# A change to a kernel

A Trainium2 kernel in raw Bass. Each change is traced through the code before it is run; then its result is given, and at the end why.

## The inputs

From the reference program:

~~~python
D_MODEL = 1024
BATCH = 1
SEQ = 256
DEPTH = 4
N_MIXERS = 3
N_A = (DEPTH + 2) // 3
N_B = (DEPTH + 1) // 3
N_C = DEPTH // 3
N_HEADS = 16
HEAD_DIM = D_MODEL // N_HEADS
D_FF = ((8 * D_MODEL // 3 + 127) // 128) * 128
ROPE_THETA = 500000.0
ROT_DIM = HEAD_DIM // 4
Q_BLOCK = 128
EPS = 1e-6
NEG = -1e30
MOBA_BLOCK = 256
MOBA_TOPK = 3
MOBA_Q_CHUNK = 32
MLA_Q_RANK = 384
MLA_KV_RANK = 256
MLA_NOPE = 64
MLA_ROPE = 32
MLA_V = 64
MLA_IN = MLA_Q_RANK + MLA_KV_RANK + MLA_ROPE
DEPTH_2 = 2
H_A = 4
DH_A = 64
W_A = H_A * 2 * DH_A
ROPE_THETA_2 = 10000.0
H_B = 8
N_B_2 = 64
W_B = H_B * N_B_2
R_W = 64
R_A = 64
R_G = 160
RWKV_LN_EPS = 64e-5
H_C = 4
DK_C = 128
DV_C = 128
W_C = H_C * DK_C
HGRN_CHUNK = 32
D_FF_2 = 2816
N_MOD = 9
P_A = 3 * W_A
P_B = 3 * W_B + R_W + R_A + R_G
P_C = 4 * W_C
P_G = 3 * D_MODEL
P_TOTAL = P_A + P_B + P_C + P_G
_drawn_inputs = setup_inputs
def setup_inputs(seed=0):
    out = dict(first_inputs(seed))
    for name, value in second_inputs(seed + 1).items():
        if name != "x":
            out[name + "_2"] = value
    return out
def setup_inputs(seed=0):
    import zlib
    import numpy as np
    out = dict(_drawn_inputs(seed))
    spreads = {}
    factors = {'norm_ffn1': 3.247,
     'norm_ffn2': 3.848,
     'mla_q_norm': 8.0,
     'mla_kv_norm': 8.0,
     'final_norm': 2.759,
     'norm_w_2': 6.021,
     'qk_norm_w_2': 22.105,
     'lambda_qk_2': 5.908,
     'subln_w_2': 200.0,
     'rwkv_w2_2': 4.087,
     'rwkv_a0_2': 8.0,
     'rwkv_k_k_2': 200.0,
     'rwkv_k_a_2': 4.399,
     'rwkv_ln_w_2': 200.0,
     'rwkv_ln_b_2': 200.0,
     'hgrn_lower_bounds_2': 8.0,
     'hgrn_norm_w_2': 37.126}
    for name, (base, spread) in spreads.items():
        noise = np.random.default_rng([zlib.crc32(name.encode()), seed]).standard_normal(out[name].shape)
        drawn = base * np.exp(spread * noise) if base else spread * noise
        out[name] = __import__('jax').numpy.asarray(drawn.astype(out[name].dtype))
    for name, factor in factors.items():
        out[name] = (out[name] * factor).astype(out[name].dtype)
    return out
~~~

## The kernel

This version passes the check below. Parts that the changes do not touch are left out, as marked.

~~~python
import math
from contextlib import ExitStack
import numpy as np
import concourse.bass as bass
from concourse import mybir
F32 = mybir.dt.float32
F32R = mybir.dt.float32r
I32 = mybir.dt.int32
ALU = mybir.AluOpType
ACT = mybir.ActivationFunctionType
AX = mybir.AxisListType
P = 128
D = 1024
KC = D // P
SEQ = 256
NT = SEQ // P
DEPTH = 4
DEPTH_2 = 2
EPS = 1e-6
NEG = -1e30
D_FF = 2816
FFB = 256
FF_STEPS = D_FF // FFB
N_HEADS = 16
DH = 64
# ... lines 26 to 29 left out
MLA_QH = MLA_NOPE + MLA_ROPE
# ... lines 31 to 44 left out
BC = W_B // P
# ... lines 46 to 57 left out
MOD_ROWS = N_MOD * KC
VEC_ROWS = [VEC_1_ROWS, VEC_2_ROWS, VEC_2_ROWS, MOD_ROWS, MOD_ROWS]
DMA = 16
def rounded(ap):
    return ap.bitcast(F32R)
class Step:
# ... lines 64 to 68 left out
    def half(self, per, add=0):
        fixed = per * (self.s // 2) + add
        return fixed if self.j is None else fixed + self.j * per
    def plus(self, k):
        return Step(self.s + k, self.j)
# ... lines 74 to 78 left out
        self.sem, self.first, self.order = sem, {}, []
# ... lines 80 to 89 left out
class Counts:
    def __init__(self):
        self.load = 0
        self.ffn = 0
        self.even = 0
        self.odd = 0
        self.norm = 0
# ... lines 97 to 102 stand in the diff
        self.sb = 0
        self.lin = 0
# ... lines 105 to 110 left out
        self.scaled = 0
# ... lines 112 to 114 left out
        self.entries = 0
# ... lines 116 to 133 left out
def program(nc, A, out):
    ctx = ExitStack()
    with ctx:
        def sb(name, shape, dt=F32):
            return ctx.enter_context(nc.sbuf_tensor(name, shape, dt))
        def sem(name):
            return ctx.enter_context(nc.semaphore(name))
        bank = [ctx.enter_context(nc.psum_tensor(f"bank{i}", [P, 512], F32)) for i in range(8)]
        proj_ps = bank[0:2]
        turn_ps = bank[2]
        down_ps = bank[3:7]
# ... lines 145 to 150 left out
        xT = sb_whole("xT", [P, KC, SEQ])
# ... lines 152 to 183 left out
        x_lo = sb("x_lo", [P, KC, SEQ])
        x_hi_parts = [sb(f"x_hi{i}", [P, BC, SEQ]) for i in range(2)]
# ... lines 186 to 210 left out
        gains = vec[:, 0, 0:96].rearrange("p (n c) -> p n c", c=KC)
# ... lines 212 to 255 left out
        modcol = sb("modcol", [P, DEPTH_2, MOD_ROWS])
        modA = sb("modA", [P, DEPTH_2, 3, KC])
# ... lines 258 to 263 left out
        pair_x_hi_parts = [wproj_hi[i][:, PAIR_COLS:KC * 512].rearrange("p (c s) -> p c s", s=SEQ) for i in range(2)]
# ... lines 265 to 329 left out
        proj_done = sem("proj_done")
# ... lines 331 to 336 left out
        x_split, act_split = sem("x_split"), sem("act_split")
        ff_silu, ff_act = sem("ff_silu"), sem("ff_act")
        ff_turn, ff_copied, ff_down = sem("ff_turn"), sem("ff_copied"), sem("ff_down")
        nm_sq, nm_scaled = sem("nm_sq"), sem("nm_scaled")
        rstd_ready = sem("rstd_ready")
        tr_even, tr_odd = sem("tr_even"), sem("tr_odd")
        ev_even, ev_odd = sem("ev_even"), sem("ev_odd")
        hid_ready = sem("hid_ready")
        x_turned, x_full, x_rounded = sem("x_turned"), sem("x_full"), sem("x_rounded")
        ff_half = sem("ff_half")
        rest_read = sem("rest_read")
        masks_ready = sem("masks_ready")
        trig_ang, trig_ready = sem("trig_ang"), sem("trig_ready")
        at_ev, at_prep = sem("at_ev"), sem("at_prep")
# ... lines 351 to 357 left out
        vec_in, vec_turned, vec_ready = sem("vec_in"), sem("vec_turned"), sem("vec_ready")
# ... lines 359 to 364 left out
        columns_ready, rows_made, rows_taken = sem("columns_ready"), sem("rows_made"), sem("rows_taken")
# ... lines 366 to 371 left out
        rw_v = Events(sem("rwkv_vector"), ("kk_sq", 1), ("rk", 1), ("expo", 1), ("scaled", 1),
# ... lines 373 to 379 left out
        inv_copied = Events(sem("inverse_copied"), ("copy", 4 * (LV - 1)))
# ... lines 381 to 415 left out
        def shift_places(b, half):
            if b < 3:
# ... lines 418 to 423 stand in the diff
            nc.gpsimd.memset(ident[:, :], 0.0)
            nc.gpsimd.memset(vec_row[:], 0.0)
# ... lines 426 to 495 left out
            def mod_part(i):
                first, last = i * MOD_TILES, (i + 1) * MOD_TILES
                pool.wait_ge(ff_act, 2 * FF_STEPS * i + 4)
# ... lines 499 to 566 left out
        def _(sp):
# ... lines 568 to 571 left out
            def ffn(gate, up, down, lead, after=None, small=None, pairs=None):
                def columns(f, w, d, gate=gate, up=up, dst=None, behind_ffn=True):
                    if dst is None:
                        if behind_ffn:
                            sp.wait_ge(rest_read, d.n(1, -1))
                        else:
                            room(w)
                        dst = wproj[w.odd][:, :]
                    dst = dst.rearrange("p (c n) -> p c n", c=KC)
                    for half in range(2):
                        rows = slice(half * BC, (half + 1) * BC)
                        for k, src in enumerate((gate, up)):
                            sp.dma_start(dst[:, rows, k * FFB:(k + 1) * FFB],
                                         src.rearrange("(c p) n -> p c n", p=P)[:, rows, bass.ds(f.n(FFB), FFB)]
                                         ).then_inc(f_in[d.odd][half], DMA)
                def rows(f, d):
                    if d.s >= 2:
                        sp.wait_ge(ff_down, d.n(1, -1))
                    sp.dma_start(wdown[d.odd][:], down.rearrange("(f c p) n -> f p c n", p=P, c=2)[
                        bass.ds(f.n(), 1)].rearrange("f p c n -> (f p) c n")).then_inc(d_in[d.odd], DMA)
                if lead:
                    columns(Step(0), Step(n.load), Step(n.ffn),
                            dst=early[1 - n.load % 2] if n.load else None, behind_ffn=False)
                def load(f, w, d):
                    columns(f.plus(1), w.plus(1), d.plus(1), behind_ffn=f.j is not None or f.s > 0 or not lead)
                    rows(f, d)
                    if small is not None and f.j is None and f.s == 0:
                        small()
                run_steps(sp, FF_STEPS - 1, 2, 0, lambda k, j:
                          load(Step(k, j), Step(n.load + k, j), Step(n.ffn + k, j)))
                if after is not None:
                    columns(Step(0), Step(n.load + FF_STEPS), Step(n.ffn + FF_STEPS), *after)
                if pairs is not None:
                    heads_in_halves(pairs, Step(0), Step(n.load + FF_STEPS))
                rows(Step(FF_STEPS - 1), Step(n.ffn + FF_STEPS - 1))
                n.load += FF_STEPS
                n.ffn += FF_STEPS
# ... lines 609 to 642 left out
            def linear(w, blocks):
                kc = w.shape[0] // P
                for lo, width in blocks:
# ... lines 646 to 649 left out
                    mid = kc // 2
# ... lines 651 to 676 left out
            def small_loads():
# ... lines 678 to 700 left out
                sp.dma_start(qkw[:].rearrange("p a b c -> p (a b c)"), A["qk_norm_w_2"].rearrange("a b c -> (a b c)").unsqueeze(0)
                              .broadcast_to([P, DEPTH_2 * 2 * DH_A])).then_inc(const_in, DMA)
                sp.dma_start(lqk[:].rearrange("p a b c -> p (a b c)"), A["lambda_qk_2"].rearrange("a b c -> (a b c)").unsqueeze(0)
                              .broadcast_to([P, DEPTH_2 * 4 * DH_A])).then_inc(const_in, DMA)
# ... lines 705 to 735 left out
        def _(pe):
# ... lines 737 to 753 left out
            def turned():
# ... lines 755 to 757 left out
            def turn_x(t, scaled):
                if scaled:
                    n.scaled += 1
                    pe.wait_ge(nm_scaled, n.scaled)
# ... lines 762 to 766 left out
                for h in range(2):
# ... lines 768 to 771 left out
                    last.then_inc(x_turned, 1)
            def x_here(t, half=1):
                pe.wait_ge(x_split, 4 * n.x + 2 * t + 1 + half)
                if t == NT - 1 and half == 1:
                    n.x += 1
            def project(w, t, lhsT, rhs, kc, dmas=2, mid=None, ps=None, entering=False):
# ... lines 778 to 786 left out
                last.then_inc(proj_done, 1)
            def split_product(ps, lhsT, rhs, first, final):
# ... lines 789 to 791 left out
                return nc.tensor.matmul(ps, rounded(a), rounded(b), start=False, stop=final, skip_group_check=True)
            def ffn(scaled, then=None, rows={}, besides=None, sums=MOD_COLS):
                def gate_up(st, w, t, mid=None, entering=False):
                    if st.s >= 1:
                        pe.wait_ge(ff_act, st.n(2, -1 + t))
                    lo, hi = (b[w.odd][:, :].rearrange("p (c n) -> p c n", c=KC) for b in (wproj_lo, wproj_hi))
                    toks = slice(t * P, (t + 1) * P)
                    x_part = {"hi": x_hi, "lo": lambda c: x_lo[:, c, :]}
# ... lines 800 to 811 stand in the diff
                        return last
# ... lines 813 to 832 stand in the diff
                    if st.s >= 1:
                        pe.wait_ge(ff_copied, st.n())
# ... lines 835 to 840 left out
                def down(st, first, final, rows=range(NT)):
                    pe.wait_ge(act_split, st.n(1, 1))
                    pe.wait_ge(rows_lo, st.n(1, 1))
                    for t in rows:
                        for c in range(2):
                            for h in range(2):
                                toks = slice((c * NT + t) * P, (c * NT + t + 1) * P)
# ... lines 848 to 905 left out
            def attend(kind, mid=None):
# ... lines 907 to 912 left out
                def load_at(k):
                    return Step(loads + k)
# ... lines 915 to 938 stand in the diff
                                                skip_group_check=True)
# ... lines 940 to 946 stand in the diff
                    w = load_at(k)
                    free_bank(k, t)
# ... lines 949 to 951 left out
                    for c in range(3):
                        nc.tensor.matmul(proj_ps[t][:, 0:192], xT[:, c, t * P:(t + 1) * P], wq[:, c, :],
                                         start=(c == 0), stop=(c == 2))
                def project_latents(k, t):
# ... lines 956 to 960 left out
                    last.then_inc(proj_done, 1)
# ... lines 962 to 1034 left out
                def out_chunks(t, chunks):
# ... lines 1036 to 1045 left out
                    if chunks[-1] == KC - 1:
                        last.then_inc(proj_done, 1)
# ... lines 1048 to 1457 left out
            def split_linear(l, b, x, w_x, kc, mid=None):
# ... lines 1459 to 1462 left out
                def products(t, of_x, of_w, start, stop):
                    for c in range(kc):
                        if t == 0 and c % (kc // 2) == 0:
                            half = c // (kc // 2)
                            if (of_x, of_w) == ("hi", "hi"):
                                pe.wait_ge(hy_hi, split_count(l, b) + 1 + half)
                            elif of_w == "lo":
                                pe.wait_ge(hy_lo, split_count(l, b) + 1 + half)
                        if t == 0 and w_x[of_x] is not None and (of_x, of_w) != ("hi", "lo") and c % (kc // len(w_x[of_x])) == 0:
                            pe.wait_ge(*w_x[of_x][c // (kc // len(w_x[of_x]))])
                        last = nc.tensor.matmul(proj_ps[t][:, :], rounded(x_of[of_x][:, c, t * P:(t + 1) * P]),
                                                rounded(w_of[of_w][:, c, :]), start=start and c == 0,
                                                stop=stop and c == kc - 1, skip_group_check=True)
                    return last
# ... lines 1477 to 1488 left out
            def hgrn(l):
# ... lines 1490 to 1507 left out
                for t in range(NT):
# ... lines 1509 to 1514 left out
                    last.then_inc(proj_done, 1)
# ... lines 1516 to 1521 left out
                for q in range(8):
                    c, toks = q // 2, slice((q % 2) * P, (q % 2 + 1) * P)
# ... lines 1524 to 1526 left out
                for i in range(n_lv):
# ... lines 1528 to 1532 left out
                    if i < len(LEVELS):
                        for q in range(8):
                            c, toks = q // 2, slice((q % 2) * P, (q % 2 + 1) * P)
# ... lines 1536 to 1596 left out
        def _(act):
            n = Counts()
            def square(t, final=False):
                if n.hidden == 0:
                    act.wait_ge(x_in, DMA)
                elif final:
                    act.wait_ge(final_ready, t + 1)
                else:
# ... lines 1605 to 1617 stand in the diff
                    act.wait_ge(f_in[f.odd][half], f.half(2 * DMA, 2 * DMA))
                    cols = slice(half * BC * 512, (half + 1) * BC * 512)
                    nc.scalar.copy(rounded(wproj_hi[w.odd][:, cols]), src[:, cols]).then_inc(cols_hi, 1)
            def round_pair(i, w, parts=range(2)):
                for half in parts:
                    act.wait_ge(pair_in[w.odd][half], i.half(3 * DMA, 3 * DMA))
                    cols = pair_half(half)
                    nc.scalar.copy(rounded(wproj_hi[w.odd][:, cols]), wproj[w.odd][:, cols]).then_inc(pair_hi, 1)
            def round_rows(f):
                act.wait_ge(d_in[f.odd], f.half(DMA, DMA))
                nc.scalar.copy(rounded(wdown_hi[f.odd][:]), wdown[f.odd][:]).then_inc(rows_rounded, 1)
            def copy_odd(kc, gain=None, bias=None, dst=xT):
                for g in range(1, (kc + 1) // 2, 2):
                    act.wait_ge(tr_odd, n.odd + 1)
                    for c in range(2 * g, min(2 * g + 2, kc)):
                        src = aux_ps[:, (c - 2 * g) * SEQ:(c - 2 * g + 1) * SEQ]
                        if gain is None:
                            last = nc.scalar.copy(dst[:, c, :], src)
                        elif bias is None:
                            last = nc.scalar.activation(dst[:, c, :], src, ACT.Copy, scale=gain(c))
                        else:
                            last = nc.scalar.activation(dst[:, c, :], src, ACT.Identity, scale=gain(c), bias=bias(c))
# ... lines 1640 to 1646 stand in the diff
                    for t in range(NT):
                        if k == 0:
                            round_columns(st.plus(1), w.plus(1), parts=[t])
                        act.wait_ge(proj_done, w.n(2, 1 + t))
                        if st.s >= 1:
                            act.wait_ge(ff_act, st.n(2, -1 + t))
                        if k == 0 and not scaled:
                            act.wait_ge(rstd_ready, n.rstd - 1 + t)
                        nc.scalar.activation(gate_sb[:, t, :], proj_ps[t][:, 0:FFB], ACT.Silu,
                                             scale=1.0 if scaled else rstd[:, t:t + 1]).then_inc(ff_silu, 1)
# ... lines 1657 to 1663 left out
                    nc.scalar.copy(rounded(actT_hi[st.odd][:, :]), turn_ps[:, :]).then_inc(ff_copied, 1)
                    if k + 2 < FF_STEPS or k + 2 == FF_STEPS and ffn_next:
                        round_columns(st.plus(2), w.plus(2))
                    if k in besides:
                        besides[k]()
                if lead and n.ffn:
                    round_columns(Step(n.ffn), Step(n.load), early[1 - n.load % 2])
                for t in range(NT):
                    if scaled:
# ... lines 1673 to 1683 stand in the diff
                n.rstd += 2
                if lead and n.ffn:
                    act.wait_ge(cols_lo, 2 * n.ffn + 2)
                run_steps(act, FF_STEPS, 3, 2, lambda k, j: step(k, Step(n.ffn + k, j), Step(n.load + k, j)))
                n.ffn += FF_STEPS
                n.load += FF_STEPS
            def evacuate(i, w, t, dst, width, scale=None):
                act.wait_ge(proj_done, w.n(2, 1 + t))
                if i.s >= 3:
                    act.wait_ge(at_pv, i.n(2, -4))
                if scale is None:
                    nc.scalar.copy(dst[:, t, 0:width], proj_ps[t][:, 0:width]).then_inc(at_ev, 1)
                else:
                    nc.scalar.activation(dst[:, t, 0:width], proj_ps[t][:, 0:width], ACT.Copy,
                                         scale=scale).then_inc(at_ev, 1)
            def copy_pt(i, hd):
# ... lines 1700 to 1702 left out
                nc.scalar.copy(probT[:, hd, :], down_ps[2 + hd][:, 0:384]).then_inc(at_ptc, 1)
            def attend(kind):
# ... lines 1705 to 1712 left out
                def copy_qk(k):
                    if k < pairs:
# ... lines 1715 to 1718 left out
                        nc.scalar.copy(qkT[:, 0, :], turn_ps[:, :]).then_inc(at_turned, 1)
                def copy_head(k, hd):
                    if k < pairs:
# ... lines 1722 to 1727 left out
                        nc.scalar.copy(qkT[0:MLA_QH, hd, :], turn_ps[0:MLA_QH, :]).then_inc((half_turned, at_turned)[hd], 1)
                def softplus_tails(k):
# ... lines 1730 to 1738 left out
                    for hd in range(2):
                        nc.scalar.activation(soft_of(hd), soft_of(hd), ACT.Ln, bias=1.0).then_inc(sb_soft, 1)
# ... lines 1741 to 1743 left out
                def weights(k, hd):
# ... lines 1745 to 1748 left out
                    for t, cols in ((1, slice(0, SEQ)), (0, slice(SEQ, SEQ + P))):
                        last = nc.scalar.activation(score_of(hd)[:, cols], score_of(hd)[:, cols], ACT.Exp,
                                                    bias=negmax[:, hd, t:t + 1],
# ... lines 1752 to 1805 left out
            def attend_diff():
# ... lines 1807 to 1813 left out
                def weights(i, hd):
                    act.wait_ge(at_l, i.n(2, 1 + hd))
                    act.wait_ge(at_o, i.n())
                    for t in range(NT):
                        last = nc.scalar.activation(score[:, hd, t], score[:, hd, t], ACT.Exp,
                                                    bias=negmax[:, hd, t:t + 1],
# ... lines 1820 to 1844 left out
            def mla():
                for b, (lo, width) in enumerate(MLA_BLOCKS):
                    for t in range(NT):
                        act.wait_ge(proj_done, 2 * n.load + 1 + t)
                        nc.scalar.activation(mla_c[:, t, lo:lo + width], proj_ps[t][:, 0:width], ACT.Copy,
                                             scale=rstd[:, t:t + 1]).then_inc(ln_ev, 1)
# ... lines 1851 to 1869 left out
            def rwkv(l):
# ... lines 1871 to 1875 left out
                def lora_out():
                    act.wait_ge(*rw_pe.at(l, "lora"))
                    w0, a0 = VEC_2["w0"], VEC_2["a0"]
                    for c in range(BC):
                        src = slice((c % 2) * SEQ, (c % 2 + 1) * SEQ)
                        nc.scalar.activation(rw_t1[:, c], down_ps[c // 2][:, src], ACT.Sigmoid,
                                             bias=vec[:, 1 + l, w0 + c:w0 + c + 1])
                        nc.scalar.activation(rw_a[:, c], down_ps[2 + c // 2][:, src], ACT.Sigmoid,
                                             bias=vec[:, 1 + l, a0 + c:a0 + c + 1])
# ... lines 1885 to 1952 left out
            def round_block(l, b, halves=range(2)):
# ... lines 1954 to 1957 left out
                for half in halves:
# ... lines 1959 to 1962 left out
                    nc.scalar.copy(rounded(block_hi(b)[:, chunks, :]), src[:, chunks, :]).then_inc(hy_hi, 1)
            def hgrn(l):
# ... lines 1965 to 1969 left out
                nc.scalar.activation(h_t, h_t, ACT.Ln, bias=1.0).then_inc(*hg_ln.next("ln"))
# ... lines 1971 to 1974 left out
                if l > 0:
# ... lines 1976 to 1978 left out
                    nc.scalar.activation(h_t, h_t, ACT.Ln, bias=1.0).then_inc(*hb_ln.next("ln"))
                for i, m in enumerate(LEVELS + [P]):
# ... lines 1981 to 1986 left out
                    if i == 0:
                        act.drain()
                        for t in range(NT):
                            act.wait_ge(proj_done, 2 * n.load + 1 + t)
                            nc.scalar.copy(first_gate[:, t, :], proj_ps[t][:, :]).then_inc(ln_ev, 1)
                        copy_odd(BC, lambda c: vec[:, 1 + l, w + c:w + c + 1],
                                 lambda c: vec[:, 1 + l, b_at + c:b_at + c + 1], oT[1])
                    if i == 1:
                        for half in range(2):
                            chunks = slice(half * BC, (half + 1) * BC)
                            nc.scalar.copy(rounded(xg_hi[:, chunks, :]), xT[:, chunks, :]).then_inc(*parts_hi.next("x"))
                    if i == 2:
                        nc.scalar.copy(rounded(o_hi[0][:]), oT[0][:]).then_inc(*parts_hi.next("o0"))
                    if i == 3:
                        act.wait_ge(*rw_v.at(l, "out"))
                        nc.scalar.copy(rounded(o_hi[1][:]), oT[1][:]).then_inc(*parts_hi.next("o1"))
# ... lines 2003 to 2009 left out
            def hybrid(l):
# ... lines 2011 to 2014 left out
                for b in range(0, 12, 2):
                    for t in range(NT if b else 0):
                        if t == 0:
                            act.wait_ge(ln_ev, 2 * (n.lin + b))
                        act.wait_ge(proj_done, 2 * (n.load + b) + 1 + t)
                        nc.scalar.activation(gate[:, t, :], proj_ps[t][:, :], ACT.Sigmoid).then_inc(ln_ev, 1)
                    if b == 2:
                        at = VEC_2["hnorm"]
                        for g, (ps, done, seen) in enumerate(((turn_ps, tr_even, n.even), (aux_ps, tr_odd, n.odd))):
                            act.wait_ge(done, seen + 1)
                            nc.scalar.activation(rounded(o_hi[2][:, 2 * g:2 * g + 2, :]),
                                                 ps[:, :].rearrange("p (c s) -> p c s", c=2), ACT.Copy,
                                                 scale=vec[:, 1 + l, at:at + 1]).then_inc(*parts_hi.next("o2"))
# ... lines 2028 to 2056 left out
            def conditioning():
                act.wait_ge(vec_ready, 1)
                nc.scalar.activation(cond[:, :], vec[:, 0, VEC_1["c"]:VEC_1["c"] + KC], ACT.Silu).then_inc(cond_ready, 1)
            def angles():
                act.wait_ge(trig_ang, 1)
                nc.scalar.activation(trig[:], ang[:], ACT.Sin).then_inc(trig_ready, 1)
            def constants():
# ... lines 2064 to 2066 left out
                nc.scalar.activation(lows[:, 3], lows[:, 3], ACT.Exp, scale=-1.0)
                act.drain()
                nc.scalar.activation(lows[:, 3], lows[:, 3], ACT.Ln, bias=1.0).then_inc(low_s, 1)
# ... lines 2070 to 2085 stand in the diff
                if l % 3 == 2:
                    mla()
# ... lines 2088 to 2094 stand in the diff
                    act.wait_ge(mod_summed, MOD_PARTS)
                for dst, src in ((lora_w[0:R_W, 0, :], A["rwkv_w2_2"][l]), (lora_w[R_W:P, 0, :], A["rwkv_a2_2"][l]),
# ... lines 2097 to 2108 stand in the diff
            act.wait_ge(out_done, DMA)
        @block.vector
        def _(v):
            n = Counts()
            V = nc.vector
            def rest_of_columns(f, w, src=None, parts=range(2)):
                src = wproj[w.odd] if src is None else src
                for half in parts:
                    v.wait_ge(cols_hi, f.n(2, 1 + half))
                    cols = slice(half * BC * 512, (half + 1) * BC * 512)
                    V.tensor_tensor(rounded(wproj_lo[w.odd][:, cols]), src[:, cols], wproj_hi[w.odd][:, cols],
                                    ALU.subtract).then_inc(cols_lo, 1)
            def rest_of_pair(i, w, parts=range(2)):
                for half in parts:
                    cols = pair_half(half)
                    v.wait_ge(pair_hi, i.n(2, 1 + half))
                    V.tensor_tensor(rounded(wproj_lo[w.odd][:, cols]), wproj[w.odd][:, cols], wproj_hi[w.odd][:, cols],
                                    ALU.subtract).then_inc(pair_lo, 1)
            def rest_of_rows(f):
                v.wait_ge(rows_rounded, f.n(1, 1))
                V.tensor_tensor(rounded(wdown_lo[f.odd][:]), wdown[f.odd][:], wdown_hi[f.odd][:],
                                ALU.subtract).then_inc(rows_lo, 1)
# ... lines 2131 to 2139 stand in the diff
                        last = V.tensor_tensor(dst, src, scale[:, BC * h:BC * (h + 1)].unsqueeze(2)
                                               .broadcast_to([P, BC, P]), ALU.mult)
                    else:
                        for c in range(BC):
# ... lines 2144 to 2157 stand in the diff
                n.rstd += 1
                v.wait_ge(rstd_ready, n.rstd)
                V.tensor_scalar(tok[:, t, :], hid[:, t, :], rstd[:, t:t + 1], None, ALU.mult).then_inc(nm_scaled, 1)
            def early_columns():
                v.wait_ge(proj_done, 2 * n.load)
                rest_of_columns(Step(n.ffn), Step(n.load + 1), early[1 - (n.load + 1) % 2])
            def enter_ffn(t, gain, scaled, lead=False):
                if scaled:
# ... lines 2166 to 2191 left out
            def ffn(ffn_next, then, row=None, rows={}, layer=None, behind={}, begun=None, pairs_next=False):
                scaled = row is not None
                def step(k, st, w):
                    for t in range(NT):
# ... lines 2196 to 2198 left out
                        if scaled:
                            V.tensor_tensor(act_sb[:, t, :], gate_sb[:, t, :], proj_ps[t][:, FFB:2 * FFB],
                                            ALU.mult).then_inc(ff_act, 1)
                        else:
                            V.scalar_tensor_tensor(act_sb[:, t, :], proj_ps[t][:, FFB:2 * FFB], rstd[:, t:t + 1],
# ... lines 2204 to 2209 stand in the diff
                    v.wait_ge(ff_copied, st.n(1, 1))
# ... lines 2211 to 2217 stand in the diff
                        take_row(*rows[k])
                    if k == FF_STEPS - 1 and layer is not None:
                        layer_scalars(layer)
                run_steps(v, FF_STEPS, 3, 2, lambda k, j: step(k, Step(n.ffn + k, j), Step(n.load + k, j)))
                n.ffn += FF_STEPS
                n.load += FF_STEPS
                if not scaled and begun is not None:
                    v.wait_ge(mod_begun, begun)
                    mod_take(aux_ps, 0, MOD_FIRST)
                elif not scaled:
# ... lines 2228 to 2230 left out
                    if n.mod == MOD_PARTS:
# ... lines 2232 to 2234 left out
                        last.then_inc(columns_ready, 1)
# ... lines 2236 to 2268 left out
            def attend(kind):
                first, loads, sticks, splits = n.pair, n.load, n.sb, n.split - N_PAIRS
                pairs = N_PAIRS
                scale = MLA_QH ** -0.5 if kind == "mla" else DH ** -0.5
# ... lines 2273 to 2369 left out
            def attend_diff(layer):
                pairs, ahead = H_A, 2
                scale = DH ** -0.5
# ... lines 2373 to 2431 left out
            def add_linear(blocks, then, gated=False):
                for lo, width in blocks:
                    for t in range(NT):
                        v.wait_ge(proj_done, 2 * n.load + 1 + t)
# ... lines 2436 to 2486 left out
            def mod_columns(l):
# ... lines 2488 to 2493 left out
                return V.scalar_tensor_tensor(modA[:, l], cols[:, :, KC:2 * KC], 1.0, w, ALU.add, ALU.mult)
# ... lines 2495 to 2498 left out
            def layer_scalars(l):
                mu, ka, sub = VEC_2["mu"], VEC_2["k_a"], VEC_2["subln"]
                V.tensor_scalar(one_less[:, 0:15], vec[:, 1 + l, mu:mu + 15], -1.0, 1.0, ALU.mult, ALU.add)
# ... lines 2502 to 2509 stand in the diff
                V.scalar_tensor_tensor(hf, f_raw.rearrange("p (c s) -> p c s", c=BC), 0.0, h_t, ALU.min, ALU.subtract)
                if l > 0:
# ... lines 2512 to 2520 left out
            def rwkv(l):
# ... lines 2522 to 2608 left out
                v.sem_inc(*rw_v.next("scaled"))
# ... lines 2610 to 2762 left out
            def hybrid(l, then):
# ... lines 2764 to 2766 left out
                for i in range(3):
                    for h, (lo, width) in enumerate(WO_BLOCKS):
# ... lines 2769 to 2771 left out
                        for t in range(NT):
# ... lines 2773 to 2779 left out
                            v.wait_ge(proj_done, 2 * n.load + 1 + t)
# ... lines 2781 to 2800 left out
                for g in range(4):
# ... lines 2802 to 2805 left out
                    V.tensor_tensor(rounded(x_lo[:, 2 * g:2 * g + 2, :]), ps[:, :].rearrange("p (c s) -> p c s", c=2),
                                    xg_hi[:, 2 * g:2 * g + 2, :], ALU.subtract).then_inc(*parts_lo.next("y"))
# ... lines 2808 to 2814 left out
            V.tensor_copy(vec[:, 0, 0:VEC_1_ROWS], turn_ps[:, 0:VEC_1_ROWS]).then_inc(vec_ready, 1)
            v.drain()
            def take_vectors():
# ... lines 2818 to 2822 left out
                v.sem_inc(vec_ready, 1)
# ... lines 2824 to 2842 left out
            def angles():
# ... lines 2844 to 2865 left out
            def bounds():
                v.wait_ge(lam_exp, 1)
                V.tensor_tensor(lam[:, :], lam_e[:, :, 0], lam_e[:, :, 1], ALU.subtract)
# ... lines 2869 to 2873 left out
                for l in range(DEPTH_2):
                    V.tensor_scalar(lam[:, l:l + 1], lam[:, l:l + 1], lam_init(l), None, ALU.add)
# ... lines 2876 to 2883 stand in the diff
                final_norm(t)
                enter_ffn(t, modulated(0, 0), True)
            enter_ffn(0, gained(0), False, True)
            for l in range(DEPTH):
                enter_ffn(1, gained(3 * l), False, l == 0)
                split = l % 3 != 2
                ffn(False, lambda: enter_mix(0, gained(3 * l + 1), False, split),
                    behind={1: take_vectors, 2: terms, 9: term_sums} if l == 0 else {}, begun=l + 1, pairs_next=split)
# ... lines 2892 to 2928 left out
PAIR_COLS = KC * 384
# ... lines 2930 to 2948 left out
def _two_pi_parts():
    parts, rest = [], 2 * math.pi
# ... lines 2951 to 2984 left out
~~~

## The check

Each version is built for the chip and then run in the instruction-level simulator with its race detector on. The run must end, and the outputs must be finite and agree with the reference within bounds. A version can fail by a data race, a semaphore race, a deadlock, NaN or inf, wrong values, a read of memory that it has not written, or a refusal by the build. The simulator fills memory that was never written with NaN and refuses most reads of bytes that still belong to an earlier tile. The race detector takes semaphore waits and drains, with what follows from them, as order. Queue order serves between TensorE's matmuls and transposes, except in the row-tile case below; on another engine it does not order a compute instruction's write after an earlier compute instruction's read, whatever the distance. It also counts as data races, when nothing orders them, two engines on one PSUM bank and 32-partition quadrant, reads included; two matmuls from different row tiles of one tiling mode into one bank and quadrant; and two Pool instructions in which different Q7 cores both read or both write the same 16 partitions, the cores being counted from each operand's start partition. A wait on an engine's compute instruction covers its earlier compute instructions. Most reads of SBUF or PSUM bytes last written under another tensor's name are refused, padding included.

## Change 1, to the kernel above

~~~diff
--- before.py
+++ after.py
@@ -97,6 +97,7 @@
         self.hidden = 0
         self.turned = 0
         self.rounded = 0
+        self.full = 0
         self.x = 0
         self.mod = 0
         self.pair = 0
@@ -418,6 +419,10 @@
                 dst = (rw_r, rw_k, rw_v_)[b]
                 return [(q, dst[:, 2 * half + q]) for q in range(2)]
             return [(0, rw_xwa), (1, rw_xg1)] if half == 0 else [(0, rw_xg2)]
+        def gained(k):
+            return gains[:, k % 3 * DEPTH + k // 3, :], None
+        def modulated(l, k):
+            return modA[:, l, k, :], modcol[:, l, 3 * k * KC:3 * k * KC + KC]
         block = ctx.enter_context(nc.Block())
         @block.gpsimd
         def _(pool):
@@ -800,12 +805,12 @@
                     w_part = {"hi": hi, "lo": lo}
                     def products(of_x, of_w, start, stop):
                         for c in range(KC):
-                            if entering and start and c % BC == 0:
-                                pe.wait_ge(x_rounded, 4 * n.entries + 2 * t + 1 + c // BC)
+                            if entering and start:
+                                pe.wait_ge(x_rounded, 16 * n.entries + 8 * t + 1 + c)
+                            if entering and of_x == "lo" and c % BC == 0:
+                                x_here(t, c // BC)
                             if t == 0 and c % BC == 0 and of_x == "hi":
                                 pe.wait_ge(cols_hi if of_w == "hi" else cols_lo, st.n(2, 1 + c // BC))
-                            if mid is not None and not scaled and start and c == BC:
-                                mid()
                             last = nc.tensor.matmul(proj_ps[t][:, :], rounded(x_part[of_x](c)[:, toks]),
                                                     rounded(w_part[of_w][:, c, :]), start=start and c == 0,
                                                     stop=stop and c == KC - 1, skip_group_check=True)
@@ -813,20 +818,17 @@
                     if t == 0 and entering and scaled:
                         products("hi", "hi", True, False)
                         products("hi", "lo", False, False)
+                        products("lo", "hi", False, True).then_inc(proj_done, 1)
                         mid()
-                        x_here(t)
-                        products("lo", "hi", False, True).then_inc(proj_done, 1)
                     elif t == 0:
                         products("hi", "hi", True, False)
                         if entering:
-                            x_here(t)
+                            mid()
                         products("lo", "hi", False, False)
                         products("hi", "lo", False, True).then_inc(proj_done, 1)
                     else:
                         products("hi", "lo", True, False).then_inc(rest_read, 1)
                         products("hi", "hi", False, False)
-                        if entering:
-                            x_here(t)
                         products("lo", "hi", False, True).then_inc(proj_done, 1)
                 def turn_act(st):
                     pe.wait_ge(ff_act, st.n(2, 2))
@@ -915,24 +917,22 @@
                 def free_bank(k, t):
                     if first + k >= 1:
                         pe.wait_ge(at_ev, pair_at(k).n(2, -1 + t))
-                def rounded_pass(k, t, of_x, of_w, mid=None):
+                def rounded_pass(k, t, of_x, of_w):
                     w = load_at(k)
                     toks = slice(t * P, (t + 1) * P)
                     part = (wproj_hi if of_w == "hi" else wproj_lo)[w.odd][:, 0:PAIR_COLS].rearrange("p (c n) -> p c n", c=KC)
                     opens, closes = (of_x, of_w) == ("hi", "hi"), of_w == "lo"
                     if opens:
                         free_bank(k, t)
-                    if k == 0 and of_x == "lo":
-                        x_here(t)
                     for c in range(KC):
-                        if k == 0 and opens and c % BC == 0:
-                            pe.wait_ge(x_rounded, 4 * n.entries + 2 * t + 1 + c // BC)
+                        if k == 0 and opens:
+                            pe.wait_ge(x_rounded, 16 * n.entries + 8 * t + 1 + c)
+                        if k == 0 and of_x == "lo" and c % BC == 0:
+                            x_here(t, c // BC)
                         if t == 0 and opens and c % BC == 0:
                             pe.wait_ge(pair_hi, 2 * (n.split + k) + 1 + c // BC)
                         if t == 0 and closes and c % BC == 0:
                             pe.wait_ge(pair_lo, 2 * (n.split + k) + 1 + c // BC)
-                        if mid is not None and c == BC:
-                            mid()
                         x = pair_x_hi(c)[:, toks] if of_x == "hi" else x_lo[:, c, toks]
                         last = nc.tensor.matmul(proj_ps[t][:, 0:384], rounded(x), rounded(part[:, c, :]),
                                                 start=opens and c == 0, stop=closes and c == KC - 1,
@@ -940,7 +940,9 @@
                     if closes:
                         last.then_inc(proj_done, 1)
                 def project_rounded(k, t, mid=None):
-                    rounded_pass(k, t, "hi", "hi", mid)
+                    rounded_pass(k, t, "hi", "hi")
+                    if mid is not None:
+                        mid()
                     rounded_pass(k, t, "lo", "hi")
                     rounded_pass(k, t, "hi", "lo")
                 def project_queries(k, t):
@@ -1605,13 +1607,24 @@
                     act.wait_ge(hid_ready, 2 * n.hidden - 1 + t)
                 nc.scalar.activation(tok[:, t, :], hid[:, t, :], ACT.Square,
                                      accum_out=sumsq[:, t:t + 1]).then_inc(nm_sq, 1)
-            def round_x(t, parts=x_hi_parts):
+            def round_x(t, gain, parts=x_hi_parts):
+                scale, bias = gain
+                toks = slice(t * P, (t + 1) * P)
                 for h in range(2):
-                    n.rounded += 1
-                    act.wait_ge(x_full, n.rounded)
-                    toks = slice(t * P, (t + 1) * P)
-                    nc.scalar.copy(rounded(parts[h][:, :, toks]),
-                                   xT[:, BC * h:BC * (h + 1), toks]).then_inc(x_rounded, 1)
+                    n.turned += 1
+                    act.wait_ge(x_turned, n.turned)
+                    if bias is not None and h == 1:
+                        n.full += 1
+                        act.wait_ge(x_full, n.full)
+                    for c in range(BC):
+                        k = BC * h + c
+                        dst, src = rounded(parts[h][:, c, toks]), down_ps[2 * t + h][:, c * P:(c + 1) * P]
+                        if bias is None:
+                            last = nc.scalar.activation(dst, src, ACT.Copy, scale=scale[:, k:k + 1])
+                        else:
+                            last = nc.scalar.activation(dst, src, ACT.Identity, scale=scale[:, k:k + 1],
+                                                        bias=bias[:, k:k + 1])
+                        last.then_inc(x_rounded, 1)
             def round_columns(f, w, src=None, parts=range(2)):
                 src = wproj[w.odd] if src is None else src
                 for half in parts:
@@ -1640,7 +1653,7 @@
                     last.then_inc(ev_odd, 1)
                     n.odd += 1
                 n.even += ((kc + 1) // 2 + 1) // 2
-            def ffn(scaled, lead, ffn_next, final=False, besides={}, pairs_next=False):
+            def ffn(scaled, lead, ffn_next, gain, final=False, besides={}, pairs_next=False):
                 def step(k, st, w):
                     if k == FF_STEPS - 1:
                         round_rows(st)
@@ -1673,11 +1686,11 @@
                         square(t)
                         if final:
                             square(t, True)
-                        round_x(t)
+                        round_x(t, gain)
                     else:
                         if t == 0 and n.ffn == 0:
                             round_columns(Step(n.ffn), Step(n.load), parts=[0])
-                        round_x(t)
+                        round_x(t, gain)
                         if t == 0 and n.ffn == 0:
                             round_columns(Step(n.ffn), Step(n.load), parts=[1])
                         square(t)
@@ -2070,16 +2083,19 @@
             def bounds():
                 act.wait_ge(low_d, 2)
                 nc.scalar.activation(lows[:, 2], lows[:, 1], ACT.Exp).then_inc(low_s, 1)
-            def squares(parts=None):
+            def squares(gain=None):
                 for t in range(NT):
-                    if parts is not None:
-                        round_x(t, parts)
+                    if gain is not None:
+                        round_x(t, gain, pair_x_hi_parts)
+                    else:
+                        n.turned += 2
                     square(t)
                 n.rstd += 2
+            act.wait_ge(vec_ready, 1)
             for l in range(DEPTH):
-                ffn(False, l == 0, False, besides=({0: conditioning}, {1: bounds}, {}, {})[l], pairs_next=l % 3 != 2)
+                ffn(False, l == 0, False, gained(3 * l), besides=({0: conditioning}, {1: bounds}, {}, {})[l], pairs_next=l % 3 != 2)
                 n.hidden += 1
-                squares(pair_x_hi_parts if l % 3 != 2 else None)
+                squares(gained(3 * l + 1) if l % 3 != 2 else None)
                 if l % 3 != 2:
                     round_pair(Step(n.split + 1), Step(n.load + 1))
                 act.wait_ge(rstd_ready, n.rstd)
@@ -2088,7 +2104,7 @@
                 else:
                     attend("sb" if l % 3 == 0 else "moba")
                     out_proj(KC)
-                ffn(False, True, True, besides={1: constants, 10: angles} if l == 0 else {})
+                ffn(False, True, True, gained(3 * l + 2), besides={1: constants, 10: angles} if l == 0 else {})
                 n.hidden += 1
             def lora_weights(l):
                 if l == 0:
@@ -2097,12 +2113,14 @@
                                  (lora_w[:, 1, :], A["rwkv_g2_2"][l, 0:P]), (lora_w[0:R_G - P, 2, :], A["rwkv_g2_2"][l, P:R_G])):
                     act.dma_start(dst, src).then_inc(small_in, DMA)
             for l in range(DEPTH_2):
-                ffn(True, False, False, l == 0)
+                if l == 0:
+                    act.wait_ge(columns_ready, 1)
+                ffn(True, False, False, modulated(l, 0), l == 0)
                 n.hidden += 1
                 squares()
                 lora_weights(l)
                 hybrid(l)
-                ffn(True, True, l < DEPTH_2 - 1)
+                ffn(True, True, l < DEPTH_2 - 1, modulated(l, 2))
                 n.hidden += 1
             act.wait_ge(hid_ready, 2 * n.hidden)
             act.dma_start(out.rearrange("b (t p) d -> p (b t) d", p=P), hid[:]).then_inc(out_done, DMA)
@@ -2131,9 +2149,21 @@
             def take_x(t, gain, hi_parts=None, rest=True):
                 scale, bias = gain
                 toks = slice(t * P, (t + 1) * P)
-                for h in range(2):
-                    n.turned += 1
-                    v.wait_ge(x_turned, n.turned)
+                if hi_parts and bias is None:
+                    for h in range(2):
+                        n.turned += 1
+                        n.rounded += 1
+                        v.wait_ge(x_rounded, 4 * n.rounded)
+                        for c in range(BC):
+                            k = BC * h + c
+                            last = V.scalar_tensor_tensor(rounded(x_lo[:, k, toks]), down_ps[2 * t + h][:, c * P:(c + 1) * P],
+                                                          scale[:, k:k + 1], hi_parts[h][:, c, toks], ALU.mult, ALU.subtract)
+                        last.then_inc(x_split, 1)
+                    return
+                for h in (1, 0) if hi_parts else (0, 1):
+                    v.wait_ge(x_turned, n.turned + 1 + h)
+                    if hi_parts and h == 0:
+                        v.wait_ge(x_rounded, 4 * n.rounded + 4)
                     src = down_ps[2 * t + h][:, :].rearrange("p (c n) -> p c n", n=P)
                     dst = xT[:, BC * h:BC * (h + 1), toks]
                     if bias is None:
@@ -2144,14 +2174,19 @@
                             k = BC * h + c
                             last = V.tensor_scalar(dst[:, c], src[:, c], scale[:, k:k + 1], bias[:, k:k + 1],
                                                    ALU.mult, ALU.add)
-                    last.then_inc(x_full if hi_parts else x_split, 1)
+                    if not hi_parts:
+                        last.then_inc(x_split, 1)
+                    elif h == 1:
+                        last.then_inc(x_full, 1)
+                n.turned += 2
                 if hi_parts and rest:
                     rest_of_x(t, hi_parts)
             def rest_of_x(t, hi_parts=x_hi_parts):
                 toks = slice(t * P, (t + 1) * P)
+                v.drain()
                 for h in range(2):
                     n.rounded += 1
-                    v.wait_ge(x_rounded, n.rounded)
+                    v.wait_ge(x_rounded, 4 * n.rounded)
                     V.tensor_tensor(rounded(x_lo[:, BC * h:BC * (h + 1), toks]), xT[:, BC * h:BC * (h + 1), toks],
                                     hi_parts[h][:, :, toks], ALU.subtract).then_inc(x_split, 1)
             def scale_rows(t):
@@ -2204,6 +2239,8 @@
                                                    gate_sb[:, t, :], ALU.mult, ALU.mult).then_inc(ff_act, 1)
                         if k == 0:
                             rest_of_columns(st.plus(1), w.plus(1), parts=[t])
+                        elif t == 0 and (k + 1 < FF_STEPS or ffn_next):
+                            rest_of_columns(st.plus(1), w.plus(1), parts=[1])
                     rest_of_rows(st)
                     if k in behind:
                         behind[k]()
@@ -2211,7 +2248,7 @@
                     V.tensor_tensor(rounded(actT_lo[st.odd][:, :]), turn_ps[:, :], actT_hi[st.odd][:, :],
                                     ALU.subtract).then_inc(act_split, 1)
                     if k + 2 < FF_STEPS or k + 2 == FF_STEPS and ffn_next:
-                        rest_of_columns(st.plus(2), w.plus(2))
+                        rest_of_columns(st.plus(2), w.plus(2), parts=[0])
                     if k + 1 == FF_STEPS and pairs_next:
                         rest_of_pair(Step(n.split), w.plus(1))
                     if k in rows:
@@ -2502,8 +2539,6 @@
                 V.tensor_scalar(one_less[:, 15:19], vec[:, 1 + l, ka:ka + BC], -1.0, 1.0, ALU.mult, ALU.add)
                 V.tensor_scalar(vec[:, 1 + l, sub:sub + 1], vec[:, 1 + l, sub:sub + 1], 1.0 - lam_init(l), None,
                                 ALU.mult)
-            def modulated(l, k):
-                return modA[:, l, k, :], modcol[:, l, 3 * k * KC:3 * k * KC + KC]
             def decays(l):
                 V.memset(hs, 0.0)
                 v.wait_ge(*hg_ln.at(l, "ln"))
@@ -2876,8 +2911,6 @@
                 V.tensor_tensor(lows[:, 4], lows[:, 0], lows[:, 1], ALU.subtract)
                 v.drain()
                 V.tensor_scalar(lows[:, 0:2], lows[:, 0:2], -1.0, None, ALU.mult).then_inc(low_d, 1)
-            def gained(k):
-                return gains[:, k % 3 * DEPTH + k // 3, :], None
             def nothing():
                 pass
             def leave_first_stack(t):
~~~

### Trace

1. Hunks in order.
   - `Counts.full` is added.
   - `gained`/`modulated` move to program scope.
   - PE `products` waits `x_rounded` per chunk (16 an entry) and `x_split` per half, and `mid()` moves.
   - `rounded_pass`/`project_rounded` get the same treatment.
   - ACT `round_x` reads PSUM `down_ps[2 * t + h]` instead of `xT`.
   - ACT `ffn` and `squares` take gains, with new waits on `vec_ready` and `columns_ready`.
   - Vector `take_x`/`rest_of_x` are rewritten (`x_full`, `x_rounded`, `x_split`, `xT`, `x_lo`).
   - Vector `rest_of_columns` is split into halves across steps.

2. Moved functions. `gained` uses `gains`, a view of `vec[:, 0, 0:96]`; `modulated` uses `modA` and `modcol`. All are defined before the block, and every engine body closes over them. The slice `scale[:, k:k+1]` is a [P, 1] column, k = 0..7, inside KC = 8. Names resolve.

3. `x_rounded` counts. `last.then_inc(x_rounded, 1)` stands inside `for c in range(BC)`, so one half gives 4, a tile 8, an entry 16. PE waits `16 * n.entries + 8 * t + 1 + c`: at entry 0, tile 0 this is 1..8, tile 1 is 9..16; at entry 1, tile 0 begins at 17. Vector adds one to `n.rounded` per half and waits `4 * n.rounded`: 4, 8, 12, 16. The old constants were 4 an entry and one a half, so the scale factor of four is uniform. The largest total is 15 entries, 240. Counts agree.

4. `x_split` and `n.x`. Each half increments once, 4 an entry. `x_here(t, c // BC)` waits `4 * n.x + 2 * t + 1 + half`: 1, 2, then 3, 4. `n.x` rises only at t = 1, half = 1, reached once, at c = 4 of the "lo" pass. No second rise occurs in the printed callers.

5. Gained path, PSUM. Could ACT and VectorE meet in one bank? ACT waits `x_turned`, reads bank h in four activations, and increments. VectorE waits `4 * n.rounded`, the fourth increment of that half, before `scalar_tensor_tensor` reads the same bank; ACT is by then in the other bank. PE's `mid` writes tile 1's banks, `down_ps[2:4]`, while these read `down_ps[0:2]`. The Trainium skill's PSUM page makes same-bank, same-quadrant access by two engines the error; none is met here. The operation has one PSUM tensor and one SBUF tensor, which that page permits.

6. Modulated path. VectorE takes h = 1 first: waits `n.turned + 2`, reads bank 2t+1, writes `xT`, increments `x_full`. ACT takes h = 0 first from bank 2t, then waits `x_full` before bank 2t+1. VectorE waits `4 * n.rounded + 4` before bank 2t. For tile 0 with `n.rounded = r`, this is ACT's first half; for tile 1 it holds if `rest_of_x(0)` has advanced the count by two. `x_full` precedes the VectorE wait in program order, so the crossing closes without a cycle. `n.full` rises once a tile, as does the increment.

7. Does the move of the "lo" pass ahead of `mid()` in the scaled entry make a cycle? PE now waits for tile 0's `x_split` before turning tile 1. That requires VectorE to finish `rest_of_x(0)` before waiting for tile 1's transposes. The default `rest=True` does it inside `take_x`; the calls in `enter_ffn` are left out, so any deferral there is not decided by a printed line. ACT rounds tile 0 before `square(1)`, so nothing printed on ACT holds it.

8. Unscaled order. PE does hi·hi, `mid()`, lo·hi, hi·lo. The hi·hi pass needs `x_rounded` 1..8 and `cols_hi`. At the first ffn ACT rounds column half 0, tile 0 of x, column half 1, `square(0)`, then `round_x(1)`, which needs `mid`. Everything before `mid` is issued before that ACT wait. No loop. The scaled branch already called `mid()` without a None test; the other binding of `mid` is left out.

9. Removed ACT wait on `x_full` in the gained path: what did it protect? ACT overwrites `x_hi` (or the tail of `wproj_hi` as `pair_x_hi`). PE's old reads precede the transposes that raise `x_turned` on PE's own queue. VectorE's old reads of `x_hi` raised `x_split`, which PE awaited before later transposes. VectorE's reads of `wproj_hi` raised `cols_lo`, also awaited by PE. `rest_of_pair` reads only columns below `PAIR_COLS`, disjoint from the tail. `x_lo` writes follow `x_rounded`, hence `x_turned`, hence PE's old reads. Ordered throughout.

10. Does anything need `xT` that the gained hi path no longer writes? The rounded products use `x_hi`, `pair_x_hi` and `x_lo`. The MLA mix (l = 2) passes no hi parts, so the second branch still writes `xT` and raises `x_split`. In `rest_of_x`, VectorE reads its own `xT`; the old order came through ACT, and now `v.drain()` stands before the reads. That closes it.

11. `n.turned` on ACT. `squares(None)` adds 2 per tile without rounding, and `round_x` adds 1 per half; VectorE adds 2 per tile in every branch. PE raises `x_turned` twice a tile. All stay in step at the MLA and hybrid entries.

12. New scale reads on ACT. `act.wait_ge(vec_ready, 1)` follows the `tensor_copy` that writes `vec[:, 0]`. `columns_ready` is raised after `modA` at the end of a first-stack ffn on VectorE, before the modulated entry, which needs them itself. ACT's wait is ahead of its next `square`, and VectorE's increment is not shown to depend on that square. `mod_columns` call lines are left out.

13. Later `down_ps` writers against ACT's new reads. PE waits all 16 `x_rounded` values, tile 1's through its opening pass `products("hi", "lo", True, False)`, before any `down`. Attention likewise passes both tiles at k = 0.

14. `rest_of_columns`. At k = 0: step 1 halves 0 and 1, then step 2 half 0. At k = 1, t = 0: step 2 half 1, then at the end step 3 half 0. At k = 5: step 6 half 1, end step 7 half 0. At k = 9: step 10 half 1, and half 0 of the next ffn if `ffn_next`; at k = 10 its half 1. Order and totals of `cols_lo` are unchanged. The wait on `cols_hi` at step k+1 is met by ACT's `round_columns(st.plus(2))` at the end of step k, whose load needs only `rest_read` k+1. PE needs the result at step k+2. No cycle; the next column load into that buffer waits for PE's `rest_read`, which follows `cols_lo`.

15. Values. hi is the rounded scaled PSUM value, lo is the fp32 remainder; `Copy` with a scale column and `Identity` with a bias column are forms `copy_odd` already uses. A last-bit difference between the two engines falls into lo.

16. Weighing. No printed line yields a fault. The riskiest access is ACT reading `down_ps` beside VectorE, closed by `v.wait_ge(x_rounded, 4 * n.rounded + 4)` and `act.wait_ge(x_full, n.full)`. The residual risk is the unseen `enter_ffn` order of step 7, which would show as a hang. The forecast is a pass.

Verdict before the run: it passes the check (chance of passing: 77 in 100).

### Result

The version passed the check. It also gave the right result on a Trainium2 chip.

## Why change 1 passed

A near version failed with a data race:

~~~text
PsumBankConflict: PSUM bank conflict (core 0): Activation READ(bank3) and the earlier DVE READ(bank3) both use PSUM bank 3, partitions 0-31, and nothing orders them: the earlier instruction is DVE instruction #1382 and engine Activation is only synchronized with DVE instructions through #1378.
[cut]
~~~

From that version to this one:

~~~diff
--- before.py
+++ after.py
@@ -98,4 +98,5 @@
         self.turned = 0
         self.rounded = 0
+        self.full = 0
         self.x = 0
         self.mod = 0
@@ -343,5 +344,5 @@
         ev_even, ev_odd = sem("ev_even"), sem("ev_odd")
         hid_ready = sem("hid_ready")
-        x_turned, x_rounded = sem("x_turned"), sem("x_rounded")
+        x_turned, x_full, x_rounded = sem("x_turned"), sem("x_full"), sem("x_rounded")
         ff_half = sem("ff_half")
         rest_read = sem("rest_read")
@@ -1613,4 +1614,7 @@
                     n.turned += 1
                     act.wait_ge(x_turned, n.turned)
+                    if bias is not None and h == 1:
+                        n.full += 1
+                        act.wait_ge(x_full, n.full)
                     for c in range(BC):
                         k = BC * h + c
@@ -2157,7 +2161,8 @@
                         last.then_inc(x_split, 1)
                     return
-                for h in range(2):
-                    n.turned += 1
-                    v.wait_ge(x_turned, n.turned)
+                for h in (1, 0) if hi_parts else (0, 1):
+                    v.wait_ge(x_turned, n.turned + 1 + h)
+                    if hi_parts and h == 0:
+                        v.wait_ge(x_rounded, 4 * n.rounded + 4)
                     src = down_ps[2 * t + h][:, :].rearrange("p (c n) -> p c n", n=P)
                     dst = xT[:, BC * h:BC * (h + 1), toks]
@@ -2172,4 +2177,7 @@
                     if not hi_parts:
                         last.then_inc(x_split, 1)
+                    elif h == 1:
+                        last.then_inc(x_full, 1)
+                n.turned += 2
                 if hi_parts and rest:
                     rest_of_x(t, hi_parts)
~~~

The riskiest place is the modulated `take_x` with `hi_parts`: VectorE reads `down_ps[2 * t + h]` to write `xT`, while ACT's `round_x` now reads the same bank for `x_hi`. PE's `x_turned` releases both engines but does not order one reader against the other.

The near version shows that gap. Both engines ran h = 0 then h = 1, each waiting only for `x_turned`. The message names DVE and Activation reads of bank3. Since `down_ps = bank[3:7]`, bank3 is `down_ps[0]`, tile 0, half 0. The pair is that branch's read and `round_x`'s: the differing lines add waits there alone and leave the gained branch and the branch without `hi_parts` in their old order, and with those waits the version passes.

Here VectorE takes h = 1 first, and before h = 0 executes `v.wait_ge(x_rounded, 4 * n.rounded + 4)`, which ACT's four half-0 activations satisfy. That orders bank3. For the other bank, `last.then_inc(x_full, 1)` after VectorE's h = 1 meets `act.wait_ge(x_full, n.full)`. ACT's half 0 needs nothing from VectorE's h = 1 beyond what PE raised, so the crossed waits cannot lock.

The deciding rule is the check's, echoed by the message and the PSUM skill page: two engines on one bank and quadrant must be ordered, reads included. The gained branch is ordered by `v.wait_ge(x_rounded, 4 * n.rounded)`.

The trace in hindsight. The forecast was right. Step 6 decided it: opposite half orders, with `x_full` and `4 * n.rounded + 4` separating the two readers; step 16 named the same access as riskiest. Recounted: 4 `x_rounded` a half, 8 a tile, 16 an entry; 11 first-stack entries plus 4 modulated give 15, so 240; `x_split` 4 an entry; `rest_of_columns` halves keep their order. Step 7 rested on left-out `enter_ffn` lines and step 12 on left-out `mod_columns` calls; the pass settles the hang doubt of step 7 for this run, and the read of `modA` before its write as well.

To carry over. When a change makes a second engine read a PSUM bank that another engine already reads, check for a wait between the two readers of each bank, since a shared producer semaphore orders neither; where they swap banks, check also that the crossed waits cannot lock.
